# A change to a kernel

A Trainium2 kernel in Tile. Each change is traced through the code before it is run; then its result is given, and at the end why.

## The inputs

From the reference program:

~~~python
D_MODEL = 1024
BATCH = 1
SEQ = 1024
DEPTH = 1
MLA_HEADS = 8
MLA_Q_LORA = 256
MLA_KV_LORA = 128
MLA_NOPE = 64
MLA_ROPE = 32
MLA_V = 64
ROPE_THETA = 10000.0
Q_BLOCK = 128
GDN_HEADS = 4
GDN_DK = 128
GDN_DV = 128
GDN_CONV = 5
GDN_CHUNK = 64
D_FF = 4 * D_MODEL
EPS = 1e-6
MLA_WIDTH = MLA_HEADS * MLA_V
GDN_QK = GDN_HEADS * GDN_DK
GDN_WIDTH = GDN_HEADS * GDN_DV
GDN_QKV = 2 * GDN_QK + GDN_WIDTH
IN_SPLITS = (MLA_Q_LORA, MLA_KV_LORA, MLA_ROPE, GDN_QKV,
             GDN_HEADS, GDN_HEADS, GDN_HEADS, GDN_HEADS,
             GDN_WIDTH, D_MODEL, D_MODEL)
D_IN = (MLA_Q_LORA + MLA_KV_LORA + MLA_ROPE + GDN_QKV + 4 * GDN_HEADS
        + GDN_WIDTH + 2 * D_MODEL)
kernel_name = "hybrid_mla_gdn_gated_merge_encoder"
_drawn_inputs = setup_inputs
def setup_inputs(seed: int = 0) -> dict:
    key = jax.random.key(seed)
    ks = jax.random.split(key, 24)
    f32 = jnp.float32
    def nrm(k, shape, fan_in):
        return jax.random.normal(k, shape, f32) * (fan_in ** -0.5)
    def gain(k, shape):
        return 1.0 + 0.01 * jax.random.normal(k, shape, f32)
    x = jax.random.normal(ks[0], (BATCH, SEQ, D_MODEL), f32)
    offset = jax.random.randint(ks[1], (BATCH, 1), 0, 1024, dtype=jnp.int32)
    positions = (jnp.arange(SEQ, dtype=jnp.int32)[None, :] + offset).astype(jnp.int32)
    a_f = jax.random.uniform(ks[10], (DEPTH, GDN_HEADS), f32, 1.0, 16.0)
    a_b = jax.random.uniform(ks[11], (DEPTH, GDN_HEADS), f32, 1.0, 16.0)
    dt_f = jnp.exp(jax.random.uniform(ks[12], (DEPTH, GDN_HEADS), f32, math.log(1e-3), math.log(1e-1)))
    dt_b = jnp.exp(jax.random.uniform(ks[13], (DEPTH, GDN_HEADS), f32, math.log(1e-3), math.log(1e-1)))
    return {
        "x": x,
        "positions": positions,
        "norm1_w": gain(ks[2], (DEPTH, D_MODEL)),
        "w_in": nrm(ks[3], (DEPTH, D_MODEL, D_IN), D_MODEL),
        "q_norm_w": gain(ks[4], (DEPTH, MLA_Q_LORA)),
        "w_uq": nrm(ks[5], (DEPTH, MLA_Q_LORA, MLA_HEADS * (MLA_NOPE + MLA_ROPE)), MLA_Q_LORA),
        "kv_norm_w": gain(ks[6], (DEPTH, MLA_KV_LORA)),
        "w_ukv": nrm(ks[7], (DEPTH, MLA_KV_LORA, MLA_HEADS * (MLA_NOPE + MLA_V)), MLA_KV_LORA),
        "conv_w": nrm(ks[8], (DEPTH, GDN_CONV, GDN_QKV), GDN_CONV),
        "a_log_f": jnp.log(a_f),
        "dt_bias_f": dt_f + jnp.log(-jnp.expm1(-dt_f)),
        "a_log_b": jnp.log(a_b),
        "dt_bias_b": dt_b + jnp.log(-jnp.expm1(-dt_b)),
        "gdn_norm_w": gain(ks[9], (DEPTH, GDN_DV)),
        "w_proj_a": nrm(ks[14], (DEPTH, MLA_WIDTH, D_MODEL), MLA_WIDTH),
        "w_proj_b": nrm(ks[15], (DEPTH, GDN_WIDTH, D_MODEL), GDN_WIDTH),
        "w_out": nrm(ks[16], (DEPTH, D_MODEL, D_MODEL), D_MODEL),
        "norm2_w": gain(ks[17], (DEPTH, D_MODEL)),
        "w_ff1": nrm(ks[18], (DEPTH, D_MODEL, D_FF), D_MODEL),
        "w_ff2": nrm(ks[19], (DEPTH, D_FF, D_MODEL), D_FF),
        "final_norm_w": gain(ks[20], (D_MODEL,)),
    }
def setup_inputs(seed=0):
    import zlib
    import numpy as np
    out = dict(_drawn_inputs(seed))
    spreads = {}
    factors = {'norm1_w': 8.0,
     'q_norm_w': 29.255,
     'kv_norm_w': 32.392,
     'a_log_b': 4.549,
     'gdn_norm_w': 38.088,
     'norm2_w': 37.686,
     'final_norm_w': 35.236}
    for name, (base, spread) in spreads.items():
        noise = np.random.default_rng([zlib.crc32(name.encode()), seed]).standard_normal(out[name].shape)
        drawn = base * np.exp(spread * noise) if base else spread * noise
        out[name] = __import__('jax').numpy.asarray(drawn.astype(out[name].dtype))
    for name, factor in factors.items():
        out[name] = (out[name] * factor).astype(out[name].dtype)
    return out
~~~

## The kernel

This version passes the check below. Parts that the changes do not touch are left out, as marked.

~~~python
import math
from contextlib import ExitStack
import numpy as np
import concourse.bass as bass
import concourse.tile as tile
from concourse import mybir
from concourse._compat import with_exitstack
from concourse.masks import make_identity
F32 = mybir.dt.float32
F32R = mybir.dt.float32r
I32 = mybir.dt.int32
AF = mybir.ActivationFunctionType
ALU = mybir.AluOpType
AX = mybir.AxisListType
PSUM = bass.MemoryType.PSUM
DRAM = bass.MemoryType.DRAM
D = 1024
S = 1024
DFF = 4096
NH = 8
H = 4
C = 128
N = S // C
EPS = 1e-6
SCALE = 1.0 / math.sqrt(96.0)
# ... lines 26 to 32 stand in the diff
NUNIT = 32
NFILL = 5
HQ = 1
DQ = 5
class Mem:
    def __init__(self, pool, tag, n):
        self.pool, self.tag, self.n = pool, tag, n
        self.live, self.k, self.peak = 0, 0, 0
    def alloc(self, r=False):
        self.live += 1
        self.k += 1
        self.peak = max(self.peak, self.live)
        assert self.live <= self.n, "no room"
        t = self.pool.tile([128, 1024], F32R if r else F32, tag=self.tag,
                           name=f"{self.tag}{self.k}", bufs=self.n)
        return Buf(self, t, r)
    def pair(self):
        return self.alloc(True), self.alloc(True)
class Buf:
    def __init__(self, mem, t, r):
        self.mem = mem
        self.r = t if r else None
        self.ap = t.bitcast(F32) if r else t
    def free(self):
        self.mem.live -= 1
def bc(ap, n):
    return ap.unsqueeze(2).to_broadcast([ap.shape[0], ap.shape[1], n])
def bcm(ap, n):
    return ap.unsqueeze(1).to_broadcast([ap.shape[0], n, ap.shape[1]])
@with_exitstack
def block_kernel(ctx: ExitStack, tc: tile.TileContext, xT, pos, cpar, gpar, w_in, w_uq, w_ukv,
                 w_proj, w_out, w_ff1, w_ff2, out, dbg=None):
    nc = tc.nc
    V, G, A, T = nc.vector, nc.gpsimd, nc.scalar, nc.tensor
    cp = ctx.enter_context(tc.tile_pool(name="cp", bufs=1))
# ... lines 68 to 70 left out
    dr = ctx.enter_context(tc.tile_pool(name="dr", bufs=1, space=DRAM))
    def dump(name, ap):
        if dbg is not None and name in dbg:
            nc.sync.dma_start(dbg[name], ap)
    up = ctx.enter_context(tc.tile_pool(name="up", bufs=1))
    mem, fill = Mem(up, "u", NUNIT), Mem(up, "f", NFILL)
    bp = ctx.enter_context(tc.tile_pool(name="bp", bufs=1))
    sp = ctx.enter_context(tc.tile_pool(name="sp", bufs=1))
    def big(name):
        return bp.tile([128, 4096], F32, tag="b", name=name)
    def pa(name):
        return psA.tile([128, 1024], F32, tag="A", name=name)
    def pb(name):
        return psB.tile([128, 512], F32, tag="B", name=name)
    ident = cp.tile([128, 128], F32, name="ident")
    make_identity(nc, ident)
    ones = cp.tile([128, 128], F32, name="ones")
    V.memset(ones, 1.0)
    par = cp.tile([128, cpar.shape[1]], F32, name="par")
    nc.sync.dma_start(par, cpar)
    gp = cp.tile([64, 2], F32, name="gp")
    nc.sync.dma_start(gp, gpar)
    N1, N2, NF, QN, KVN, GN, CW, FREQ, PHI = 0, 8, 16, 24, 26, 27, 28, 88, 89
    def pcol(i):
        return par[:, i:i + 1]
    eps_t = cp.tile([128, 4], F32, name="eps_t")
    V.memset(eps_t[:, 0:1], EPS)
    V.memset(eps_t[:, 1:2], 128.0 * EPS * EPS)
    V.memset(eps_t[:, 2:3], 1.0)
    def wtile(src, name, eng=None):
        raw = wp.tile([128, 1024], F32, tag="wraw", name=f"{name}_r", bufs=3)
        nc.sync.dma_start(raw, src)
        hi = wp.tile([128, 1024], F32R, tag="whi", name=f"{name}_h", bufs=2)
        A.copy(hi, raw)
        lo = wp.tile([128, 1024], F32R, tag="wlo", name=f"{name}_l", bufs=2)
        (eng or V).tensor_tensor(lo, raw, hi.bitcast(F32), ALU.subtract)
        return hi, lo
# ... lines 108 to 111 left out
    def mm3(ps, w, k0, xs):
        n = len(xs)
        for k, x in enumerate(xs):
            wk = w[0][:, (k0 + k) * 128:(k0 + k + 1) * 128]
            mm_pass(ps, wk, x[0].r, k == 0, False)
            mm_pass(ps, wk, x[1].r, False, False)
        for k, x in enumerate(xs):
            mm_pass(ps, w[1][:, (k0 + k) * 128:(k0 + k + 1) * 128], x[0].r, False, k == n - 1)
# ... lines 120 to 123 left out
        ps = pa(name)
# ... lines 125 to 130 left out
    def ln_exp_table(after):
        pre = A.preload_act_table_set("natural_log_exp_and_others")
        tc.add_manual_dep(pre.ins, after.ins.name, nosync, reason="table")
        def before(ins):
            tc.add_manual_dep(ins.ins, pre.ins.name, nosync, reason="table")
        return before
    def rsqrt(dst, ps, scale, eps, m, t, after=None, eng=V):
        before = ln_exp_table(after) if after is not None else lambda ins: None
        before(A.activation(dst, ps, AF.Ln, bias=eps, scale=scale))
        A.activation(dst, dst, AF.Exp, scale=-0.5)
        A.activation(t, dst, AF.Square)
        A.activation(m, ps, AF.Identity, bias=eps, scale=scale)
        if eng is V:
            V.scalar_tensor_tensor(t, t, -0.5, m, ALU.mult, ALU.mult)
            V.scalar_tensor_tensor(dst, t, 1.5, dst, ALU.add, ALU.mult)
        else:
            eng.tensor_tensor(t, t, m, ALU.mult)
            eng.tensor_scalar(t, t, -0.5, 1.5, ALU.mult, ALU.add)
            eng.tensor_tensor(dst, dst, t, ALU.mult)
    cnt = [0]
    def half(name):
        cnt[0] += 1
        return sp.tile([128, 512], F32, tag="s", name=f"{name}{cnt[0]}", bufs=4)
    def rsqrt_bc(dst, ps, scale, eps, after=None, eng=V):
        for i, sl in enumerate(HS):
            rsqrt(dst.ap[:, sl], ps[:, sl], scale, eps, half("m"), half("t"),
                  None if i else after, eng)
    w0, xt = [], []
    nw = par[:, N1:N1 + 8]
    for k in range(8):
        if k < 2:
            raw = wp.tile([128, 1024], F32, tag="wraw", name=f"wi{k}_r", bufs=3)
            w0.append(raw)
            w3, src = (x.rearrange("p (k c) -> p k c", k=8) for x in (raw, w_in[k]))
            parts = (slice(0, 2), slice(2, 8))
            nc.sync.dma_start(w3[:, parts[0]], src[:, parts[0]])
        xt.append(mem.alloc())
        nc.sync.dma_start(xt[k].ap, xT[k * 128:(k + 1) * 128, :])
        if k < 2:
            nc.sync.dma_start(w3[:, parts[1]], src[:, parts[1]])
            for ks in parts:
                V.tensor_tensor(w3[:, ks], w3[:, ks], bc(nw[:, ks], 128), ALU.mult)
    pz = [pa("ps_z0"), pa("ps_z1")]
    for i, k in [(i, k) for k in range(K0) for i in range(2)] + \
            [(i, k) for i in range(2) for k in range(K0, 8)]:
        mm_pass(pz[i], w0[i][:, k * 128:(k + 1) * 128], xt[k].ap, k == 0, k == 7)
    psn = [pb("ps_n1a"), pb("ps_n1b")]
    acc = fill.alloc()
    for k in range(8):
        sq = acc if k == 0 else fill.alloc()
        last = A.activation(sq.ap, xt[k].ap, AF.Square)
        if 0 < k < 7:
            V.tensor_tensor(acc.ap, acc.ap, sq.ap, ALU.add)
            sq.free()
    with tc.high_priority(1000):
        for i, t in enumerate((acc, sq)):
            for sl, ps in zip(HS, psn):
                T.matmul(ps, ones, t.ap[:, sl], start=i == 0, stop=i == 1)
    acc.free()
    sq.free()
    r1 = fill.alloc()
    for i in range(2):
        rsqrt(r1.ap[:, HS[i]], psn[i], 1.0 / D, eps_t[:, 0:1], half("m"), half("t"),
              None if i else last)
    zb = big("ZB")
    zb = [zb[:, 0:1024], zb[:, 1024:2048]]
    for ps, z in zip(pz, zb):
        V.tensor_tensor(z, ps, r1.ap, ALU.mult)
    xs = []
    for k in range(8):
        xn = fill.alloc()
        V.scalar_tensor_tensor(xn.ap, xt[k].ap, pcol(N1 + k), r1.ap, ALU.mult, ALU.mult)
        h, l = mem.pair()
# ... lines 204 to 221 stand in the diff
            z = zt.ap
        c = CW + ch * 5
        A.activation(dst, z, AF.Copy, scale=pcol(c + 2))
        for t in (0, 1, 3, 4):
            o = t - 2
            d0, d1 = max(0, -o), S - max(0, o)
            V.scalar_tensor_tensor(dst[:, d0:d1], z[:, d0 + o:d1 + o], pcol(c + t),
# ... lines 229 to 239 stand in the diff
            pst = pb(f"ps_st{h}_{q}")
            for n in range(4):
                o = (q * 4 + n) * C
                T.transpose(pst[:, n * C:(n + 1) * C], src.ap[:, o:o + C], ident)
# ... lines 244 to 374 stand in the diff
            for n in range(4):
# ... lines 376 to 447 stand in the diff
        ps = pa(name)
        for i, t in enumerate(tiles):
            for sl in HS:
                sq = half("q")
                last = A.activation(sq, t.ap[:, sl], AF.Square)
                T.matmul(ps[:, sl], ones, sq, start=i == 0, stop=i == count - 1)
        r = fill.alloc()
        rsqrt_bc(r, ps, 1.0 / dim, eps_t[:, 0:1], last, G)
        res = []
        for i, t in enumerate(tiles):
            G.tensor_scalar(t.ap, t.ap, pcol(wcol + i), 1.0, ALU.mult, ALU.mult)
            G.tensor_tensor(t.ap, t.ap, r.ap, ALU.mult)
            hh, ll = mem.pair()
            split(hh, ll, t.ap, G)
            t.free()
# ... lines 463 to 518 stand in the diff
        for p0, b0, j0 in ((64, i * 16, 0), (0, 32 + i * 16, 64)):
            p = slice(p0, p0 + 64)
            A.dma_start(odv[p], d_gc[b0:b0 + 16, j0:j0 + 64].unsqueeze(0)
                              .to_broadcast([64, 16, 64]))
            V.tensor_tensor(odv[p], bc(st[p, i_gc, b0:b0 + 16], 64), odv[p], ALU.add)
            A.activation(odv[p], odv[p], AF.Exp, scale=-1.0)
            for e in range(2):
# ... lines 526 to 543 stand in the diff
        xf, x2_ = (xx.ap.rearrange("p (t b c) -> p t b c", t=2, b=8)[:, i] for i in range(2))
        tt = tx.ap.rearrange("p (t b c) -> p t b c", t=2, b=8)[:, 0]
        G.memset(zf[hi, :, lo], 0.0)
        G.memset(zb[lo, :, hi], 0.0)
        for f in range(2):
            p = slice(f * 64, (f + 1) * 64)
            A.dma_start(xf[p], d_xv[0, f][:, bs])
            A.dma_start(zb[p, :, p], d_xv[1, f][:, bs])
        of = OFv[g // 2][:, (g % 2) * 8:(g % 2 + 1) * 8]
        ptz, ptx = pb(f"ptz{g}"), pb(f"ptx{g}")
        for b in range(8):
            o = slice(b * 64, (b + 1) * 64)
            T.transpose(ptz[lo, o], xf[lo, b, :], ident[lo, lo])
            T.matmul(ptz[hi, o], xf[hi, b, :], ident[hi, hi], start=True, stop=True)
            T.matmul(ptx[hi, o], zb[hi, b, hi], ident[hi, hi], start=True, stop=True)
        pz3 = ptz.rearrange("p (b c) -> p b c", b=8)
        A.copy(zf[lo, :, lo], pz3[lo])
        V.tensor_copy(zf[hi, :, hi], pz3[hi])
        A.copy(x2_[hi], ptx.rearrange("p (b c) -> p b c", b=8)[hi])
        pt1 = pb(f"pt1{g}")
        for b in range(8):
            o = slice(b * 64, (b + 1) * 64)
            T.matmul(pt1[lo, o], of[hi, b, :], zf[hi, b, hi], start=True, stop=True)
            T.matmul(pt1[hi, o], of[lo, b, :], zb[lo, b, lo], start=True, stop=True)
        V.tensor_tensor(tt, pt1.rearrange("p (b c) -> p b c", b=8), bc(st[:, i_r, bs], 64), ALU.mult)
        pt2 = pb(f"pt2{g}")
        for b in range(8):
            o = slice(b * 64, (b + 1) * 64)
            T.matmul(pt2[lo, o], xf[lo, b, :], tt[lo, b, :], start=True, stop=True)
            T.matmul(pt2[hi, o], x2_[hi, b, :], tt[hi, b, :], start=True, stop=True)
        p23 = pt2.rearrange("p (b c) -> p b c", b=8)
        A.mul(zf[lo, :, hi], p23[lo], -1.0)
        A.mul(zb[hi, :, lo], p23[hi], -1.0)
        V.tensor_tensor(zf, zf, bc(st[:, i_be, bs], 128), ALU.mult)
# ... lines 578 to 592 stand in the diff
    KST, VST = [mem.alloc() for _ in range(H)], [mem.alloc() for _ in range(H)]
    for h in range(H):
        nc.sync.dma_start(VST[h].ap, d_vs[h])
        nc.sync.dma_start(KST[h].ap, d_ks[h])
    def nh(lst, n, h):
        return lst[h].ap[:, n * C:(n + 1) * C]
    KQ = []
    for n2 in range(N // 2):
        psq = pa(f"ps_kq{n2}")
        for n in (2 * n2, 2 * n2 + 1):
            cs = slice(n * C, (n + 1) * C)
            for h in range(H):
                o = (n % 2) * 512 + h * 128
                T.matmul(psq[:, o:o + 128], kT[h].ap[:, cs], qT[h].ap[:, cs], start=True, stop=True)
        t = mem.alloc()
        rcol = st[:, i_r, 0:32].rearrange("p (h n) -> p n h", h=H)[:, 2 * n2:2 * n2 + 2, :]
        V.tensor_tensor(t.ap.rearrange("p (n h c) -> p n h c", n=2, h=H),
                        psq.rearrange("p (n h c) -> p n h c", n=2, h=H),
                        rcol.unsqueeze(3).to_broadcast([128, 2, H, C]), ALU.mult)
        KQ.append(t)
    OT = [mem.alloc().ap for _ in range(H)]
    state = [None, None]
    hsl = [slice(h * 128, (h + 1) * 128) for h in range(H)]
    prep = {}
    def scan_prep(step, d):
        n = step if d == 0 else N - 1 - step
        cs = slice(n * C, (n + 1) * C)
        t0 = fill.alloc()
# ... lines 621 to 623 left out
        nc.sync.dma_start(arv, src.unsqueeze(0).to_broadcast([128, H, C]))
        if step:
            A.activation(qs, ar, AF.Exp)
        sg = 1 if d == 0 else -1
        G.affine_select(out=arv, in_=arv, pattern=[[0, H], [sg, C]], base=0,
                        channel_multiplier=-sg, compare_op=ALU.is_ge, fill=-1e6)
        if step:
            for h in range(H):
                G.tensor_tensor(qs[:, hsl[h]], qs[:, hsl[h]], qT[h].ap[:, cs], ALU.mult)
        for h in range(H):
            c = d * 32 + h * N + n
            ins = A.activation(ar[:, hsl[h]], ar[:, hsl[h]], AF.Exp, bias=st[:, i_gc, c:c + 1])
            if step == 0:
                before(ins)
        V.tensor_tensor(ar, ar, KQ[n // 2].ap[:, (n % 2) * 512:(n % 2 + 1) * 512], ALU.mult)
        prep[step, d] = t0, ar, qs
    def st_k(c):
# ... lines 641 to 643 left out
        if step:
            pk = pb(f"ps_k{d}_{n}")
            for h in range(H):
                T.matmul(pk[:, hsl[h]], kT[h].ap[:, cs], state[d][:, hsl[h]], start=True, stop=True)
            for h in range(H):
                V.scalar_tensor_tensor(c["R"][:, hsl[h]], pk[:, hsl[h]],
                                       st[:, i_cw, cols[h]:cols[h] + 1], nh(VST, n, h),
                                       ALU.mult, ALU.add)
    def st_v(c):
        step, d, n, cs, cols = c["key"]
        Zd = ZF if d == 0 else ZB
        pv = pb(f"ps_v{d}_{n}")
        for h in range(H):
            T.matmul(pv[:, hsl[h]], Zd[h][:, n, :], c["R"][:, hsl[h]] if step else nh(VST, n, h),
# ... lines 658 to 660 left out
        if step < N - 1:
# ... lines 662 to 750 left out
    def attn_out(h, qp):
# ... lines 752 to 756 left out
        for kg in range(2):
            for k in range(4):
                kb = kg * 4 + k
# ... lines 760 to 788 left out
    before = ln_exp_table(last)
# ... lines 790 to 883 left out
        for _ in q:
# ... lines 885 to 919 left out
        ps = pa(f"ps_w{m}")
# ... lines 921 to 931 left out
        A.activation(a.r, Y[m], AF.Copy, scale=pcol(N2 + m))
# ... lines 933 to 985 left out
    for mp in range(4):
# ... lines 987 to 990 left out
        w2.append((a.r, b.r))
    xsq, r3 = mem.alloc(), mem.alloc()
    def finish(sl, n):
        ps = pb(f"ps_n3{n}")
        T.matmul(ps[:, 0:n], ones, xsq.ap[:, sl], start=True, stop=True)
        rsqrt(r3.ap[:, sl], ps[:, 0:n], 1.0 / D, eps_t[:, 0:1], half("m")[:, 0:n], half("t")[:, 0:n])
# ... lines 997 to 1003 left out
    for t0, t1 in PIECES:
        sl, n = slice(t0, t1), t1 - t0
        for m in range(8):
            wh, wl = w2[m // 2]
            ps = pb(f"ps_y{m}_{t0}")
            for j, (w, i) in enumerate(((wh, 0), (wh, 1), (wl, 0))):
                for k in range(4):
                    o = ((m % 2) * 4 + k) * 128
                    x = us[NG - 1][k][i].r
                    T.matmul(ps[:, 0:n], w[:, o:o + 128], x[:, sl], start=j + k == 0,
                             stop=j == 2 and k == 3)
            V.tensor_tensor(Y[m][:, sl], ps[:, 0:n], Y[m][:, sl], ALU.add)
            if m == 0:
                A.activation(xsq.ap[:, sl], Y[m][:, sl], AF.Square)
            else:
                sq = half("q")
                A.activation(sq[:, 0:n], Y[m][:, sl], AF.Square)
                (G if m < 6 else V).tensor_tensor(xsq.ap[:, sl], xsq.ap[:, sl], sq[:, 0:n], ALU.add)
# ... lines 1022 to 1024 left out
    for _ in rest:
        pass
    if dbg is not None:
        print("peak", mem.peak, "live", mem.live)
# ... lines 1029 to 1032 left out
def _layout(i):
    f = np.float32
    a = {}
    a["xT"] = np.ascontiguousarray(np.asarray(i["x"])[0].T)
    a["pos"] = np.ascontiguousarray(np.asarray(i["positions"])[0])
# ... lines 1038 to 1040 left out
    cpar[:, 0:8] = np.asarray(i["norm1_w"])[0].reshape(8, 128).T
    cpar[:, 8:16] = np.asarray(i["norm2_w"])[0].reshape(8, 128).T
    cpar[:, 16:24] = np.asarray(i["final_norm_w"]).reshape(8, 128).T
    cpar[:, 24:26] = np.asarray(i["q_norm_w"])[0].reshape(2, 128).T
    cpar[:, 26] = np.asarray(i["kv_norm_w"])[0]
    cpar[:, 27] = np.asarray(i["gdn_norm_w"])[0]
    cpar[:, 28:88] = np.asarray(i["conv_w"])[0].T.reshape(12, 128, 5).transpose(1, 0, 2).reshape(128, 60)
    cpar[64:128, 88] = np.tile(inv, 4)
    cpar[64:96, 89] = math.pi / 2
    cpar[96:112, 89] = math.pi
    a["cpar"] = cpar
    gpar = np.empty((64, 2), f)
    for c, (n0, n1) in enumerate((("dt_bias_f", "dt_bias_b"), ("a_log_f", "a_log_b"))):
        gpar[:, c] = np.repeat(np.concatenate([np.asarray(i[n0])[0], np.asarray(i[n1])[0]]), N)
    a["gpar"] = gpar
    w = np.asarray(i["w_in"])[0]
    misc = np.zeros((D, 128), f)
    misc[:, 0:16] = w[:, 1952:1968]
    misc[:, 64:96] = w[:, 384:416]
# ... lines 1060 to 1068 stand in the diff
        o = uq[:, h * 96:(h + 1) * 96]
        nope, r1, r2 = o[:, 0:64], o[:, 64:80], o[:, 80:96]
        cols += [r1, r2, r2, r1, nope] if h % 2 else [nope, r1, r2, r2, r1]
    a["w_uq"] = np.ascontiguousarray(_blocks(np.concatenate(cols, 1)).reshape(2, 4, 128, 256)
                                     .transpose(0, 2, 1, 3).reshape(2, 128, 1024))
    ukv = np.asarray(i["w_ukv"])[0].reshape(128, NH, 2, 64)
    a["w_ukv"] = np.ascontiguousarray(ukv.transpose(0, 2, 1, 3).reshape(128, 1024))
    a["w_proj"] = np.concatenate([_blocks(np.asarray(i["w_proj_a"])[0]),
                                  _blocks(np.asarray(i["w_proj_b"])[0])], 2)
    a["w_out"] = _blocks(np.asarray(i["w_out"])[0])
    a["w_ff1"] = _blocks(np.asarray(i["w_ff1"])[0])
    f2 = np.asarray(i["w_ff2"])[0].reshape(8, 4, 128, 4, 2, 128)
    a["w_ff2"] = np.ascontiguousarray(f2.transpose(0, 3, 2, 4, 1, 5).reshape(32, 128, 1024))
    return {k: np.ascontiguousarray(v) for k, v in a.items()}
_ORDER = ["xT", "pos", "cpar", "gpar", "w_in", "w_uq", "w_ukv", "w_proj", "w_out", "w_ff1", "w_ff2"]
def kernel(**inputs):
# ... lines 1085 to 1090 left out
    out = nc.dram_tensor("outT", (D, S), F32, kind="ExternalOutput").ap()
# ... lines 1092 to 1094 left out
    return np.ascontiguousarray(r.results[0]["outT"].T)[None]
~~~

## The check

Each version is built for the chip and then run in the instruction-level simulator with its race detector on. The run must end, and the outputs must be finite and agree with the reference within bounds. A version can fail by a data race, a semaphore race, a deadlock, NaN or inf, wrong values, a read of memory that it has not written, or a refusal by the build. The simulator fills memory that was never written with NaN and refuses most reads of bytes that still belong to an earlier tile. Tile gives a tile its slot at its first write; tiles of one tag take their slots in the order in which the code first writes them, while other ready work may be reordered; a deadlock over slots is found when the kernel is built.

## Change 1, to the kernel above

~~~diff
--- before.py
+++ after.py
@@ -26,7 +26,7 @@
 GMIN = -120.0
 MAGIC = 12582912.0
 HALF = 512
-ZAT = 12
+ORDER = "kkmkklrGGGGstvvvvicgSSSSgcQQgQQgQQgQQggKKKKVVVVggggoozgzgzgzgqqqqgggg"
 PIECES = tuple((i, i + 256) for i in range(0, S, 256))
 K0 = 5
 LEAD, LAG = 3, 1
@@ -204,18 +204,15 @@
         split(h, l, xn.ap, G if k % 2 else V)
         xn.free()
         xs.append((h, l))
-    wi = [0]
-    def z_tile():
-        i = wi[0]
-        wi[0] += 1
+    def z_tile(i):
         if i < 2:
             return zb[i]
         w = wtile(w_in[i], f"wi{i}", G)
         ps = pa(f"ps_z{i}")
         mm3(ps, w, 0, xs)
         return ps
-    def conv_tile(dst, ch, slow=False):
-        z = z_tile()
+    def conv_tile(dst, i, ch, slow=False):
+        z = z_tile(i)
         if slow:
             zt = fill.alloc()
             A.copy(zt.ap, z)
@@ -229,11 +226,13 @@
                                    dst[:, d0:d1], ALU.mult, ALU.add)
         if slow:
             zt.free()
-        A.activation(dst, dst, AF.Silu)
+        return A.activation(dst, dst, AF.Silu)
     kT = [mem.alloc() for _ in range(H)]
     kn = cp.tile([128, 32], F32, name="kn")
     d_ks = dr.tile([H, 128, 1024], F32, name="d_ks")
     d_vs = dr.tile([H, 128, 1024], F32, name="d_vs")
+    kn_last, vl, vT, qT, Gv, OFv, ZF, ZB, tabs, wts = [], [], {}, {}, {}, {}, [], [], [], {}
+    late = [None]
     def stack(src, h, dram):
         t = fill.alloc()
         for q in range(2):
@@ -244,131 +243,133 @@
             A.copy(t.ap[:, HS[q]], pst)
         A.dma_start(dram[h], t.ap)
         return t
-    def k_tile(h, slow=False):
-        conv_tile(kT[h].ap, 4 + h, slow)
+    def s_k(h):
+        conv_tile(kT[h].ap, h, 4 + h)
         t = stack(kT[h], h, d_ks)
         for n in range(N):
             ins = A.activation(t.ap[:, n * C:(n + 1) * C], t.ap[:, n * C:(n + 1) * C], AF.Square,
                                accum_out=kn[:, h * N + n:h * N + n + 1])
         t.free()
-        return ins
-    for h in range(2):
-        k_tile(h)
-    r1.free()
-    for t in xt:
-        t.free()
-    ps = z_tile()
-    zm = mem.alloc()
-    A.copy(zm.ap, ps)
-    d_misc = dr.tile([16, 1024], F32, name="d_misc")
-    G.dma_start(d_misc, zm.ap[0:16, :])
-    for h in range(2, H):
-        last = k_tile(h)
-    vl1, vl2 = mem.alloc(), mem.alloc()
+        kn_last[:] = [ins]
+        if h == 1:
+            r1.free()
+            for t in xt:
+                t.free()
+    zm, d_misc = [], dr.tile([16, 1024], F32, name="d_misc")
+    def s_m(_):
+        ps = z_tile(4)
+        zm.append(mem.alloc())
+        A.copy(zm[0].ap, ps)
+        G.dma_start(d_misc, zm[0].ap[0:16, :])
     (i_gc, i_be, i_r, i_kd, i_cw, i_br, i_a, i_b, i_c, i_s0, i_s1, i_s2) = range(12)
-    def L(i, p=slice(0, 64), c=slice(None)):
-        t = vl1 if i < 8 else vl2
-        return t.ap.rearrange("p (q c) -> p q c", q=8)[p, i % 8, c]
-    G.dma_start(L(i_a), d_misc[0:8, :].rearrange("r (n c) -> (r n) c", c=C))
-    G.dma_start(L(i_b), d_misc[8:16, :].rearrange("r (n c) -> (r n) c", c=C))
-    A.activation(L(i_be), L(i_b), AF.Sigmoid)
-    ta, tb, tcc, hor = L(i_a), L(i_b), L(i_c), L(i_s0)
-    V.tensor_scalar(ta, ta, gp[:, 0:1], None, ALU.add)
-    V.scalar_tensor_tensor(tb, ta, -1.0, ta, ALU.mult, ALU.max)
-    A.activation(tb, tb, AF.Exp, scale=-1.0)
-    V.tensor_scalar(tcc, tb, 2.0, None, ALU.add)
-    V.reciprocal(tcc, tcc)
-    V.tensor_tensor(tb, tb, tcc, ALU.mult)
-    V.tensor_tensor(tcc, tb, tb, ALU.mult)
-    V.tensor_scalar(hor, tcc, 1.0 / 17.0, None, ALU.mult)
-    for d in (15, 13, 11, 9, 7, 5, 3):
-        V.scalar_tensor_tensor(hor, hor, 1.0 / d, tcc, ALU.add, ALU.mult)
-    V.scalar_tensor_tensor(hor, hor, 1.0, tb, ALU.add, ALU.mult)
-    V.tensor_scalar(ta, ta, 0.0, None, ALU.max)
-    V.scalar_tensor_tensor(ta, hor, 2.0, ta, ALU.mult, ALU.add)
     sm = cp.tile([64, 4], F32, name="sm")
-    A.activation(sm[:, 0:1], gp[:, 1:2], AF.Exp)
-    V.tensor_scalar(sm[:, 0:1], sm[:, 0:1], -1.0, None, ALU.mult)
-    V.tensor_scalar(ta, ta, sm[:, 0:1], GMIN, ALU.mult, ALU.max)
-    lo32, hi32, rev = slice(0, 32), slice(32, 64), slice(None, None, -1)
-    V.tensor_tensor_scan(L(i_gc, lo32), ones[lo32, :], L(i_a, lo32), 0.0, ALU.mult, ALU.add)
-    V.tensor_tensor_scan(L(i_gc, hi32, rev), ones[hi32, :], L(i_a, hi32, rev), 0.0,
-                         ALU.mult, ALU.add)
     rk = cp.tile([128, 64], F32, name="rk")
     rt = cp.tile([128, 64], F32, name="rt")
-    rsqrt(rk[:, 0:32], kn, 1.0, eps_t[:, 0:1], rt[:, 0:32], rt[:, 32:64], last)
-    V.tensor_copy(rk[:, 32:64], rk[:, 0:32])
-    psr = pb("ps_r")
-    T.transpose(psr[0:64, 0:128], rk, ident)
-    A.copy(L(i_r), psr[0:64, 0:128])
-    gc, be, rr, kd, cw, br = (L(i) for i in (i_gc, i_be, i_r, i_kd, i_cw, i_br))
-    V.tensor_copy(sm[lo32, 1:2], L(i_gc, lo32, slice(127, 128)))
-    V.tensor_copy(sm[hi32, 1:2], L(i_gc, hi32, slice(0, 1)))
-    A.activation(kd, gc, AF.Exp, scale=-1.0, bias=sm[:, 1:2])
-    V.tensor_tensor(kd, kd, rr, ALU.mult)
-    A.activation(cw, gc, AF.Exp)
-    V.scalar_tensor_tensor(cw, cw, -1.0, rr, ALU.mult, ALU.mult)
-    V.tensor_tensor(br, be, rr, ALU.mult)
-    A.activation(sm[:, 2:3], sm[:, 1:2], AF.Exp)
-    psv = pb("ps_v")
-    for i in range(6):
-        T.transpose(psv[:, i * 64:(i + 1) * 64], L(i), ident[0:64, 0:64])
     st = cp.tile([128, 6, 64], F32, name="st")
-    V.tensor_copy(st, psv[:, 0:384].rearrange("p (a b) -> p a b", a=6))
-    V.tensor_scalar(st[:, i_gc, :], st[:, i_gc, :], -1.0, None, ALU.mult)
     dg = cp.tile([64, 64], F32, name="dg")
-    V.tensor_scalar(dg, ident[0:64, 0:64], sm[:, 2:3], None, ALU.mult)
-    pse = pb("ps_e")
-    T.matmul(pse[:, 0:64], ones[0:64, :], dg, start=True, stop=True)
     egl = cp.tile([128, 64], F32, name="egl")
-    V.tensor_copy(egl, pse[:, 0:64])
-    G.tensor_copy(L(i_s0, lo32), L(i_gc, lo32))
-    V.tensor_scalar(L(i_s0, hi32), L(i_gc, hi32), -1.0, None, ALU.mult)
-    G.tensor_copy(L(i_s1, lo32), L(i_br, lo32))
-    G.tensor_copy(L(i_s1, hi32), L(i_r, hi32))
-    V.tensor_scalar(L(i_s2, lo32), L(i_r, lo32), -1.0, None, ALU.mult)
-    V.tensor_scalar(L(i_s2, hi32), L(i_br, hi32), -1.0, None, ALU.mult)
     d_vl = dr.tile([4, 64, 128], F32, name="d_vl")
-    for q, i in enumerate((i_s0, i_s1, i_s2, i_gc)):
-        G.dma_start(d_vl[q], L(i))
     sv = cp.tile([128, 3, 64], F32, name="sv")
-    G.dma_start(sv, d_vl[0:3].rearrange("q r (f a) -> (r f) q a", a=64))
-    vl1.free()
-    vl2.free()
+    lo32, hi32, rev = slice(0, 32), slice(32, 64), slice(None, None, -1)
+    def L(i, p=slice(0, 64), c=slice(None)):
+        t = vl[i // 8]
+        return t.ap.rearrange("p (q c) -> p q c", q=8)[p, i % 8, c]
+    def s_l(_):
+        vl.extend([mem.alloc(), mem.alloc()])
+        G.dma_start(L(i_a), d_misc[0:8, :].rearrange("r (n c) -> (r n) c", c=C))
+        G.dma_start(L(i_b), d_misc[8:16, :].rearrange("r (n c) -> (r n) c", c=C))
+        A.activation(L(i_be), L(i_b), AF.Sigmoid)
+        ta, tb, tcc, hor = L(i_a), L(i_b), L(i_c), L(i_s0)
+        V.tensor_scalar(ta, ta, gp[:, 0:1], None, ALU.add)
+        V.scalar_tensor_tensor(tb, ta, -1.0, ta, ALU.mult, ALU.max)
+        A.activation(tb, tb, AF.Exp, scale=-1.0)
+        V.tensor_scalar(tcc, tb, 2.0, None, ALU.add)
+        V.reciprocal(tcc, tcc)
+        V.tensor_tensor(tb, tb, tcc, ALU.mult)
+        V.tensor_tensor(tcc, tb, tb, ALU.mult)
+        V.tensor_scalar(hor, tcc, 1.0 / 17.0, None, ALU.mult)
+        for d in (15, 13, 11, 9, 7, 5, 3):
+            V.scalar_tensor_tensor(hor, hor, 1.0 / d, tcc, ALU.add, ALU.mult)
+        V.scalar_tensor_tensor(hor, hor, 1.0, tb, ALU.add, ALU.mult)
+        V.tensor_scalar(ta, ta, 0.0, None, ALU.max)
+        V.scalar_tensor_tensor(ta, hor, 2.0, ta, ALU.mult, ALU.add)
+        A.activation(sm[:, 0:1], gp[:, 1:2], AF.Exp)
+        V.tensor_scalar(sm[:, 0:1], sm[:, 0:1], -1.0, None, ALU.mult)
+        V.tensor_scalar(ta, ta, sm[:, 0:1], GMIN, ALU.mult, ALU.max)
+        V.tensor_tensor_scan(L(i_gc, lo32), ones[lo32, :], L(i_a, lo32), 0.0, ALU.mult, ALU.add)
+        V.tensor_tensor_scan(L(i_gc, hi32, rev), ones[hi32, :], L(i_a, hi32, rev), 0.0,
+                             ALU.mult, ALU.add)
+        rsqrt(rk[:, 0:32], kn, 1.0, eps_t[:, 0:1], rt[:, 0:32], rt[:, 32:64], kn_last[0])
+        V.tensor_copy(rk[:, 32:64], rk[:, 0:32])
+        psr = pb("ps_r")
+        T.transpose(psr[0:64, 0:128], rk, ident)
+        A.copy(L(i_r), psr[0:64, 0:128])
+        gc, be, rr, kd, cw, br = (L(i) for i in (i_gc, i_be, i_r, i_kd, i_cw, i_br))
+        V.tensor_copy(sm[lo32, 1:2], L(i_gc, lo32, slice(127, 128)))
+        V.tensor_copy(sm[hi32, 1:2], L(i_gc, hi32, slice(0, 1)))
+        A.activation(kd, gc, AF.Exp, scale=-1.0, bias=sm[:, 1:2])
+        V.tensor_tensor(kd, kd, rr, ALU.mult)
+        A.activation(cw, gc, AF.Exp)
+        V.scalar_tensor_tensor(cw, cw, -1.0, rr, ALU.mult, ALU.mult)
+        V.tensor_tensor(br, be, rr, ALU.mult)
+        A.activation(sm[:, 2:3], sm[:, 1:2], AF.Exp)
+        psv = pb("ps_v")
+        for i in range(6):
+            T.transpose(psv[:, i * 64:(i + 1) * 64], L(i), ident[0:64, 0:64])
+        V.tensor_copy(st, psv[:, 0:384].rearrange("p (a b) -> p a b", a=6))
+        V.tensor_scalar(st[:, i_gc, :], st[:, i_gc, :], -1.0, None, ALU.mult)
+        V.tensor_scalar(dg, ident[0:64, 0:64], sm[:, 2:3], None, ALU.mult)
+        pse = pb("ps_e")
+        T.matmul(pse[:, 0:64], ones[0:64, :], dg, start=True, stop=True)
+        V.tensor_copy(egl, pse[:, 0:64])
+        G.tensor_copy(L(i_s0, lo32), L(i_gc, lo32))
+        V.tensor_scalar(L(i_s0, hi32), L(i_gc, hi32), -1.0, None, ALU.mult)
+        G.tensor_copy(L(i_s1, lo32), L(i_br, lo32))
+        G.tensor_copy(L(i_s1, hi32), L(i_r, hi32))
+        V.tensor_scalar(L(i_s2, lo32), L(i_r, lo32), -1.0, None, ALU.mult)
+        V.tensor_scalar(L(i_s2, hi32), L(i_br, hi32), -1.0, None, ALU.mult)
+        for q, i in enumerate((i_s0, i_s1, i_s2, i_gc)):
+            G.dma_start(d_vl[q], L(i))
+        G.dma_start(sv, d_vl[0:3].rearrange("q r (f a) -> (r f) q a", a=64))
+        for t in vl:
+            t.free()
     d_rt = dr.tile([2, 128, 1024], F32, name="d_rt")
-    rte, ang, tn = mem.alloc(), mem.alloc(), mem.alloc()
     q64 = slice(64, 128)
-    pin = tn.ap.bitcast(I32)
-    nc.sync.dma_start(pin[q64], pos.unsqueeze(0).to_broadcast([64, S]))
-    an, tq = ang.ap[q64], tn.ap[q64]
-    V.tensor_copy(an, pin[q64])
-    V.tensor_scalar(an, an, par[q64, FREQ:FREQ + 1], None, ALU.mult)
-    c1 = 6.25
-    c2 = round((2 * math.pi - c1) * 4096) / 4096
-    c3 = round((2 * math.pi - c1 - c2) * 2 ** 19) / 2 ** 19
-    c4 = 2 * math.pi - c1 - c2 - c3
-    for f in (4096.0, 1.0):
-        V.tensor_scalar(tq, an, 1.0 / (2 * math.pi * f), None, ALU.mult)
-        V.tensor_scalar(tq, tq, MAGIC, None, ALU.add)
-        V.tensor_scalar(tq, tq, MAGIC, None, ALU.subtract)
-        for c in (c1, c2, c3, c4):
-            V.scalar_tensor_tensor(an, tq, -c * f, an, ALU.mult, ALU.add)
-    V.tensor_scalar(an, an, par[q64, PHI:PHI + 1], None, ALU.add)
-    V.tensor_scalar(tq, an, math.pi, 2 * math.pi, ALU.is_gt, ALU.mult)
-    V.tensor_tensor(an, an, tq, ALU.subtract)
-    lim = 3.14159250259
-    V.tensor_scalar(an, an, -lim, lim, ALU.max, ALU.min)
-    A.activation(an, an, AF.Sin)
-    G.memset(rte.ap[0:64, :], SCALE)
-    V.tensor_scalar(rte.ap[q64, :], an, SCALE, None, ALU.mult)
-    A.dma_start(d_rt[0], rte.ap)
-    A.dma_start(d_rt[1, 0:64], rte.ap[64:128])
-    A.dma_start(d_rt[1, 64:128], rte.ap[0:64])
-    rte.free()
-    tn.free()
+    ang = []
+    def s_r(_):
+        rte, tn = mem.alloc(), mem.alloc()
+        ang.append(mem.alloc())
+        pin = tn.ap.bitcast(I32)
+        nc.sync.dma_start(pin[q64], pos.unsqueeze(0).to_broadcast([64, S]))
+        an, tq = ang[0].ap[q64], tn.ap[q64]
+        V.tensor_copy(an, pin[q64])
+        V.tensor_scalar(an, an, par[q64, FREQ:FREQ + 1], None, ALU.mult)
+        c1 = 6.25
+        c2 = round((2 * math.pi - c1) * 4096) / 4096
+        c3 = round((2 * math.pi - c1 - c2) * 2 ** 19) / 2 ** 19
+        c4 = 2 * math.pi - c1 - c2 - c3
+        for f in (4096.0, 1.0):
+            V.tensor_scalar(tq, an, 1.0 / (2 * math.pi * f), None, ALU.mult)
+            V.tensor_scalar(tq, tq, MAGIC, None, ALU.add)
+            V.tensor_scalar(tq, tq, MAGIC, None, ALU.subtract)
+            for c in (c1, c2, c3, c4):
+                V.scalar_tensor_tensor(an, tq, -c * f, an, ALU.mult, ALU.add)
+        V.tensor_scalar(an, an, par[q64, PHI:PHI + 1], None, ALU.add)
+        V.tensor_scalar(tq, an, math.pi, 2 * math.pi, ALU.is_gt, ALU.mult)
+        V.tensor_tensor(an, an, tq, ALU.subtract)
+        lim = 3.14159250259
+        V.tensor_scalar(an, an, -lim, lim, ALU.max, ALU.min)
+        A.activation(an, an, AF.Sin)
+        G.memset(rte.ap[0:64, :], SCALE)
+        V.tensor_scalar(rte.ap[q64, :], an, SCALE, None, ALU.mult)
+        A.dma_start(d_rt[0], rte.ap)
+        A.dma_start(d_rt[1, 0:64], rte.ap[64:128])
+        A.dma_start(d_rt[1, 64:128], rte.ap[0:64])
+        rte.free()
+        tn.free()
     d_g = dr.tile([H, N, 2, 64, 64], F32, name="d_g")
-    Gv = []
-    for h in range(H):
+    SYs = []
+    def s_G(h):
         t = mem.alloc()
         for q in range(2):
             psg = pb(f"ps_g{h}_{q}")
@@ -376,72 +377,75 @@
                 kc = kT[h].ap[:, (q * 4 + n) * C:(q * 4 + n + 1) * C]
                 T.matmul(psg[:, n * C:(n + 1) * C], kc, kc, start=True, stop=True)
             A.copy(t.ap[:, HS[q]], psg)
-        Gv.append(t.ap.rearrange("p (n c) -> p n c", n=N))
+        Gv[h] = t.ap.rearrange("p (n c) -> p n c", n=N)
         for f in range(2):
             G.dma_start(d_g[h, :, f].rearrange("n a b -> a n b"),
                         Gv[h][f * 64:(f + 1) * 64, :, f * 64:(f + 1) * 64])
-    SY = big("SY")
-    for d in range(2):
-        G.dma_start(SY[d * 64:(d + 1) * 64, :], d_g.rearrange("h n f a b -> (h n f) (a b)"))
-    SYv = SY.rearrange("p (a b) -> p a b", a=64)
-    for q in range(4):
-        a0 = q * 16
-        sdt = mem.alloc()
-        sd, sy = sdt.ap.rearrange("p (a b) -> p a b", a=16), SYv[:, a0:a0 + 16, :]
-        V.tensor_tensor(sd, bc(sv[:, 0, a0:a0 + 16], 64), bcm(sv[:, 0, :], 16), ALU.subtract)
-        V.tensor_scalar(sd, sd, 0.0, None, ALU.min)
-        A.activation(sd, sd, AF.Exp)
-        V.tensor_tensor(sy, sy, sd, ALU.mult)
-        V.tensor_tensor(sy, sy, bc(sv[:, 1, a0:a0 + 16], 64), ALU.mult)
-        V.tensor_tensor(sy, sy, bcm(sv[:, 2, :], 16), ALU.mult)
-        G.affine_select(out=sy, in_=sy, pattern=[[1, 16], [-1, 64]], base=a0, channel_multiplier=0,
-                        compare_op=ALU.is_gt, fill=0.0)
-        sdt.free()
-    G.memset(SY[:, ::65], 1.0)
-    dump("sy0", SY)
-    krs = mem.alloc()
+    def s_s(_):
+        SY = big("SY")
+        for d in range(2):
+            G.dma_start(SY[d * 64:(d + 1) * 64, :], d_g.rearrange("h n f a b -> (h n f) (a b)"))
+        SYs.append(SY)
+        SYv = SY.rearrange("p (a b) -> p a b", a=64)
+        for q in range(4):
+            a0 = q * 16
+            sdt = mem.alloc()
+            sd, sy = sdt.ap.rearrange("p (a b) -> p a b", a=16), SYv[:, a0:a0 + 16, :]
+            V.tensor_tensor(sd, bc(sv[:, 0, a0:a0 + 16], 64), bcm(sv[:, 0, :], 16), ALU.subtract)
+            V.tensor_scalar(sd, sd, 0.0, None, ALU.min)
+            A.activation(sd, sd, AF.Exp)
+            V.tensor_tensor(sy, sy, sd, ALU.mult)
+            V.tensor_tensor(sy, sy, bc(sv[:, 1, a0:a0 + 16], 64), ALU.mult)
+            V.tensor_tensor(sy, sy, bcm(sv[:, 2, :], 16), ALU.mult)
+            G.affine_select(out=sy, in_=sy, pattern=[[1, 16], [-1, 64]], base=a0, channel_multiplier=0,
+                            compare_op=ALU.is_gt, fill=0.0)
+            sdt.free()
+        G.memset(SY[:, ::65], 1.0)
     d_kr = dr.tile([64, 1024], F32, name="d_kr")
-    G.tensor_tensor(zm.ap[q64], zm.ap[q64], an, ALU.mult)
-    A.copy(krs.ap[64:96, :], zm.ap[96:128, :])
-    A.copy(krs.ap[96:128, :], zm.ap[64:96, :])
-    G.tensor_tensor(krs.ap[q64], krs.ap[q64], zm.ap[q64], ALU.add)
-    A.dma_start(d_kr, krs.ap[q64])
-    for t in (ang, krs, zm):
-        t.free()
-    vT = [mem.alloc() for _ in range(H)]
-    for h in range(H):
-        conv_tile(vT[h].ap, 8 + h, slow=True)
-    tp = mem.alloc()
-    for j in range(1, 63):
-        m = 63 - j
-        t = tp.ap[:, 0:m * j].rearrange("p (a b) -> p a b", a=m)
-        V.tensor_tensor(t, SYv[:, j + 1:64, j:j + 1].to_broadcast([128, m, j]),
-                        SYv[:, j:j + 1, 0:j].to_broadcast([128, m, j]), ALU.mult)
-        V.tensor_tensor(SYv[:, j + 1:64, 0:j], SYv[:, j + 1:64, 0:j], t, ALU.add)
-    tp.free()
-    dump("sy1", SY)
+    def s_t(_):
+        krs = mem.alloc()
+        G.tensor_tensor(zm[0].ap[q64], zm[0].ap[q64], ang[0].ap[q64], ALU.mult)
+        A.copy(krs.ap[64:96, :], zm[0].ap[96:128, :])
+        A.copy(krs.ap[96:128, :], zm[0].ap[64:96, :])
+        G.tensor_tensor(krs.ap[q64], krs.ap[q64], zm[0].ap[q64], ALU.add)
+        A.dma_start(d_kr, krs.ap[q64])
+        for t in (ang[0], krs, zm[0]):
+            t.free()
+    def s_v(h):
+        vT[h] = mem.alloc()
+        conv_tile(vT[h].ap, 5 + h, 8 + h, slow=True)
+    def s_S(h):
+        stack(vT[h], h, d_vs).free()
+        vT[h].free()
     d_x = dr.tile([128, 64, 64], F32, name="d_x")
-    for i in range(4):
-        nc.sync.dma_start(d_x[i * 32:i * 32 + 32], SYv[i * 32:i * 32 + 32])
+    def s_i(_):
+        SYv = SYs[0].rearrange("p (a b) -> p a b", a=64)
+        tp = mem.alloc()
+        for j in range(1, 63):
+            m = 63 - j
+            t = tp.ap[:, 0:m * j].rearrange("p (a b) -> p a b", a=m)
+            V.tensor_tensor(t, SYv[:, j + 1:64, j:j + 1].to_broadcast([128, m, j]),
+                            SYv[:, j:j + 1, 0:j].to_broadcast([128, m, j]), ALU.mult)
+            V.tensor_tensor(SYv[:, j + 1:64, 0:j], SYv[:, j + 1:64, 0:j], t, ALU.add)
+        tp.free()
+        for i in range(4):
+            nc.sync.dma_start(d_x[i * 32:i * 32 + 32], SYv[i * 32:i * 32 + 32])
     d_z = dr.tile([20, 128, 1024], F32, name="d_z")
-    ng = [0]
-    def gate():
-        i = ng[0]
-        ng[0] += 1
-        ps = z_tile()
+    def s_g(i):
+        ps = z_tile(16 + i)
         t = fill.alloc()
-        ins = A.activation(t.ap, ps, AF.Silu if i < 4 else AF.Sigmoid)
+        late[0] = A.activation(t.ap, ps, AF.Silu if i < 4 else AF.Sigmoid)
         A.dma_start(d_z[i], t.ap)
         t.free()
-        return ins
     d_q = dr.tile([NH, 128, 1024], F32, name="d_q")
     d_k = dr.tile([NH // 2, 128, 1024], F32, name="d_k")
     d_v = dr.tile([8, 128, 512], F32, name="d_v")
-    def lora_norm(count, dim, wcol, name):
+    lat = {}
+    def lora_norm(z0, count, dim, wcol, name):
         tiles = []
         ps = None
         for i in range(count):
-            pz_ = z_tile()
+            pz_ = z_tile(z0 + i)
             t = fill.alloc()
             A.copy(t.ap, pz_)
             tiles.append(t)
@@ -463,56 +467,51 @@
             res.append((hh, ll))
         r.free()
         return res
-    cqn = lora_norm(2, 256, QN, "ps_cq")
-    gate()
-    for h in range(H):
-        stack(vT[h], h, d_vs).free()
-    for t in vT:
-        t.free()
-    gate()
-    ckn = lora_norm(1, 128, KVN, "ps_ck")[0]
-    tabs = [mem.alloc(), mem.alloc()]
-    for i in range(2):
-        nc.sync.dma_start(tabs[i].ap, d_rt[i])
-    for h in range(NH):
+    def s_c(i):
+        if i == 0:
+            lat[0] = lora_norm(9, 2, 256, QN, "ps_cq")
+        else:
+            lat[1] = lora_norm(11, 1, 128, KVN, "ps_ck")[0]
+    def s_Q(h):
+        if h == 0:
+            tabs.extend([mem.alloc(), mem.alloc()])
+            for i in range(2):
+                nc.sync.dma_start(tabs[i].ap, d_rt[i])
         if h % 4 == 0:
-            wq = wtile(w_uq[h // 4], f"wq{h}", G)
+            wts["q"] = wtile(w_uq[h // 4], f"wq{h}", G)
         psq = pa(f"ps_q{h}")
-        mm3(psq, wq, (h % 4) * 2, cqn)
+        mm3(psq, wts["q"], (h % 4) * 2, lat[0])
         t = fill.alloc()
         A.copy(t.ap, psq)
         G.tensor_tensor(t.ap, t.ap, tabs[h % 2].ap, ALU.mult)
         A.dma_start(d_q[h], t.ap)
         t.free()
-        if h % 2:
-            gate()
-    gate()
-    wkv = wtile(w_ukv, "wkv", G)
-    for h in range(NH // 2):
+        if h == NH - 1:
+            for t in [x for p in lat[0] for x in p] + tabs:
+                t.free()
+    def s_K(h):
+        if h == 0:
+            wts["k"] = wtile(w_ukv, "wkv", G)
         psk = pa(f"ps_kk{h}")
-        mm3(psk, wkv, h, [ckn])
+        mm3(psk, wts["k"], h, [lat[1]])
         t = fill.alloc()
         A.copy(t.ap, psk)
         A.dma_start(d_k[h], t.ap)
         t.free()
-    for kb in range(8):
-        ks = slice(kb * 128, (kb + 1) * 128)
-        psv = pb(f"ps_vv{kb}")
-        for i, (a, b) in enumerate(((0, 0), (0, 1), (1, 0))):
-            T.matmul(psv, ckn[a].r[:, ks], wkv[b][:, 512:1024], start=i == 0, stop=i == 2)
-        t = half("v")
-        A.copy(t, psv)
-        A.dma_start(d_v[kb], t)
-    for a, b in cqn + [ckn]:
-        a.free()
-        b.free()
-    for t in tabs:
-        t.free()
-    while ng[0] < ZAT:
-        gate()
+    def s_V(i):
+        for kb in (2 * i, 2 * i + 1):
+            ks = slice(kb * 128, (kb + 1) * 128)
+            psv = pb(f"ps_vv{kb}")
+            for j, (a, b) in enumerate(((0, 0), (0, 1), (1, 0))):
+                T.matmul(psv, lat[1][a].r[:, ks], wts["k"][b][:, 512:1024], start=j == 0, stop=j == 2)
+            t = half("v")
+            A.copy(t, psv)
+            A.dma_start(d_v[kb], t)
+        if i == 3:
+            for t in lat[1]:
+                t.free()
     d_gc = d_vl[3]
-    OFv = []
-    for i in range(2):
+    def s_o(i):
         od, of = mem.alloc(), mem.alloc()
         odv = od.ap.rearrange("p (b j) -> p b j", b=16)
         ofv = of.ap.rearrange("p (b j) -> p b j", b=16)
@@ -526,18 +525,18 @@
                 V.tensor_tensor(ofv[p, e * 8:(e + 1) * 8], Gv[i * 2 + e][p, :, j0:j0 + 64],
                                 odv[p, e * 8:(e + 1) * 8], ALU.mult)
             V.tensor_tensor(ofv[p], ofv[p], bc(st[p, i_br, b0:b0 + 16], 64), ALU.mult)
-        OFv.append(ofv)
+        OFv[i] = ofv
         od.free()
-    for h in range(H):
-        mem.live -= 1
+        mem.live -= 2
     d_xv = d_x.rearrange("(d b f) a c -> d f a b c", d=2, f=2)
     lo, hi = slice(0, 64), slice(64, 128)
-    ZF, ZB = [], []
-    ZFb = big("ZF")
-    def z_assemble(g):
+    ZFb = []
+    def s_z(g):
+        if g == 0:
+            ZFb.append(big("ZF"))
         bs = slice(g * 8, (g + 1) * 8)
         zb = mem.alloc()
-        ZF.append(ZFb[:, g * 1024:(g + 1) * 1024].rearrange("p (b c) -> p b c", b=8))
+        ZF.append(ZFb[0][:, g * 1024:(g + 1) * 1024].rearrange("p (b c) -> p b c", b=8))
         ZB.append(zb.ap.rearrange("p (b c) -> p b c", b=8))
         zf, zb = ZF[g], ZB[g]
         xx, tx = fill.alloc(), fill.alloc()
@@ -578,15 +577,19 @@
         V.tensor_tensor(zb, zb, bc(st[:, i_be, 32 + g * 8:40 + g * 8], 128), ALU.mult)
         xx.free()
         tx.free()
-    for g in range(4):
-        z_assemble(g)
-        gate()
-    mem.live -= 2
-    qT = [mem.alloc() for _ in range(H)]
-    for h in range(H):
-        conv_tile(qT[h].ap, h, slow=True)
-    while ng[0] < 20:
-        last = gate()
+        if g % 2:
+            mem.live -= 1
+    def s_q(h):
+        qT[h] = mem.alloc()
+        late[0] = conv_tile(qT[h].ap, 12 + h, h, slow=True)
+    steps = {"k": s_k, "m": s_m, "l": s_l, "r": s_r, "G": s_G, "s": s_s, "t": s_t, "v": s_v,
+             "S": s_S, "i": s_i, "g": s_g, "c": s_c, "Q": s_Q, "K": s_K, "V": s_V, "o": s_o,
+             "z": s_z, "q": s_q}
+    seen = dict.fromkeys(steps, 0)
+    for c in ORDER:
+        steps[c](seen[c])
+        seen[c] += 1
+    last = late[0]
     for h, l in xs:
         h.free()
         l.free()
@@ -1060,9 +1063,7 @@
     misc[:, 96:112] = w[:, 400:416]
     misc[:, 112:128] = w[:, 384:400]
     a["w_in"] = _blocks(np.concatenate(
-        [w[:, 928:1184], misc, w[:, 1184:1440], w[:, 1440:1952], w[:, 0:256], w[:, 1968:2224],
-         w[:, 256:384], w[:, 2224:1968 + 128 * (ZAT + 4)], w[:, 416:928],
-         w[:, 1968 + 128 * (ZAT + 4):4528]], 1))
+        [w[:, 928:1440], misc, w[:, 1440:1952], w[:, 0:384], w[:, 416:928], w[:, 1968:4528]], 1))
     uq = np.asarray(i["w_uq"])[0]
     cols = []
     for h in range(NH):
~~~

### Trace

1. The hunks in order.
 - Constants: `ZAT = 12` goes, the string `ORDER` arrives.
 - `z_tile(i)` and `conv_tile(dst, i, ch, slow)` take an explicit block index into `w_in`; `conv_tile` returns its Silu.
 - `k_tile` becomes `s_k`; r1 and xt (tags "f", "u") are freed at h == 1.
 - misc, gate vectors, rope table, Gram, SY, krs, v conv and inversion become `s_m`, `s_l`, `s_r`, `s_G`, `s_s`, `s_t`, `s_v`, `s_i`; `stack` of v becomes `s_S`.
 - Gates, lora norms, q, k, v projections become `s_g`, `s_c`, `s_Q`, `s_K`, `s_V`.
 - `s_o`, `s_z`, `s_q` follow, then a dispatch loop over `ORDER`.
 - `_layout` reorders the columns of `w_in`.

2. Count the letters. `ORDER` reads: kk m kk l r GGGG s t vvvv i c g SSSS g c QQg QQg QQg QQg g KKKK VVVV gggg oo z g z g z g z g qqqq gggg. Totals: k 4, m 1, l 1, r 1, G 4, s 1, t 1, v 4, i 1, c 2, S 4, Q 8, K 4, V 4, o 2, z 4, q 4. Gates: 1+1+4+1+4+4+4 = 19 by that split, yet `d_z` has 20 entries. Spelling the string out settles it: "kkmkklrGGGGstvvvvicgSSSSgcQQgQQgQQgQQggKKKKVVVVggggoozgzgzgzgqqqqgggg". After "ic" comes g (1), after SSSS g (2), then four in the QQg groups (6), one further before KKKK (7), gggg (11), four with z (15), gggg (19).

3. Question: is gate 19 ever produced? Old code: one gate after cqn (1), one after the stack frees (2), four in the q loop (6), one before wkv (7), then `while ng[0] < ZAT` up to 12, that is five, then four with z (16), then up to 20. The new string holds four letters between "VVVV" and "oo": V V V V g g g g o o. So 7+4 = 11, 15 after z, and the tail "qqqqgggg" gives 19. `s_g(i)` runs for i = 0..18 and writes `d_z[0..18]`, reading `w_in[16..34]`. Width: 4528−1968 = 2560 columns, 20 blocks, so `w_in[35]` is never used.

4. Who reads `d_z[19]`? The gates are GDN_WIDTH = 512 (4 blocks, Silu for `i < 4`) and two D_MODEL groups (16 blocks, Sigmoid). The twentieth block is the last 128 columns of the second merge gate, needed for output block m = 7. The reader lies in the omitted lines around `ps = pa(f"ps_w{m}")`; `d_z = dr.tile([20, 128, 1024]...)` is unchanged and those lines are untouched by the diff. The passing code filled 20. The count matters, so a recheck of the letters is due in the next step.

5. Recount by position in tens: "kkmkklrGGG" "Gstvvvvicg" "SSSSgcQQgQ" "QgQQgQQggK" "KKKVVVVggg" "goozgzgzgz" "gqqqqgggg". Lowercase g per ten: 0, 1, 1 ("SSSSgcQQgQ" has g at 5 and at 9, so 2), "QgQQgQQggK" has g at 2, 5, 8, 9, so 4, "KKKVVVVggg" 3, "goozgzgzgz" g at 1, 5, 7, 9, so 4, "gqqqqgggg" 5. Sum 0+1+2+4+3+4+5 = 19. The Q count: two plus one in the third ten (3), in the fourth Q at 1, 3, 4, 6, 7 (5): 8. The total of 69 characters agrees: 4+1+1+1+4+1+1+4+1+2+4+8+4+4+2+4+4 = 50, plus 19.

6. Column layout against indices. New blocks: 928:1440 is 4 (k, indices 0..3), misc 4, 1440:1952 is 5..8 (v), 0:384 is 9..11 (q lora 9, 10; kv 11), 416:928 is 12..15 (q conv), then 16..35. `s_k(h)` uses h, `s_m` 4, `s_v` 5+h, `lora_norm(9, 2,…)`, `lora_norm(11, 1,…)`, `12 + h`, `16 + i`. Every index matches, and `w_in[0]`, `w_in[1]` remain the k blocks preloaded as `wi0`, `wi1`.

7. Names before reads. `s_l` reads `kn_last[0]` after four `s_k`. `s_t` needs `ang[0]` from r and `zm[0]` from m: in order. `s_i` reads `SYs[0]` after s. `s_S(h)` follows all v. `s_Q` needs `lat[0]` from the first c; `s_K`, `s_V` need `lat[1]` from the second. `s_o` uses `Gv`, `st`, `d_gc = d_vl[3]`, all written. `ln_exp_table(last)` gets `late[0]`, the last gate's instruction. Nothing is unbound; `qT`, `vT`, `Gv`, `OFv` as dicts serve `[h]` indexing, and the printed readers index them that way.

8. Weight tags: `wts["q"]` at h = 0 is a "whi"/"wlo" pair with bufs=2. Between h = 0 and h = 3 only `g` at one place calls `wtile` (after QQ), which takes the second slot; at h = 4 the new `wq` follows two gates since the first. After QQ g QQ g, gate two takes whichever slot is free first, gate one's or that of `wq`, whose last reader is h = 3, already issued. `wkv` at K: no wtile between K and the end of V. Each slot's old readers precede the new writer, so no cycle forms.

9. "u" slots. `s_o` frees `od` and drops two Gv per trip while keeping `of`; `s_z` drops one at g = 1 and at g = 3, the two `of` tiles. `vT` allocated one at a time at v, freed at S. Peak count under 32: xs 16, kT 4, then zm, vl 2; r adds 3; before xt is freed at h = 1: 16+8+4 = 28. At r: 16+4+1+3 = 24. At G: +4, rte and tn freed, 26 live; at s 27; krs 27 then 24; v 28; tp 29; c adds 4 (lat[0]) with tp freed: 32 by the first c, with vT still live. 16 xs + 4 kT + 4 Gv + 4 vT + 4 = 32, equal to n. S drops 4 to 28; second c +2, tabs +2: 32. Ends at 32, `assert self.live <= self.n` holds. After Q: 26; V: 24; o: up to 26 and down; z: 4 zb; q 4. Room exists.

10. Effect of the missing gate. `d_z` is a DRAM tile and block 19 has no writer. The reader of gate block 19 is in the left-out lines, but the tensor keeps its 20 entries and merge needs all 16 Sigmoid blocks for 8 output tiles. A load of `d_z[19]` then touches memory that was never written, which the simulator fills with NaN. Whether the first report is an uninitialised read or the NaN itself is the only open point; the tile framework also sees a tile partly written, with no write to that region.

11. Forecast: indices, tags and room close, the tightest at 32 of 32. The certain fault is 19 gates for 20 blocks, on every schedule. It should show first as a read of memory never written, with NaN in the output as the next likeliest form.

Verdict before the run: it reads memory that it has not written, or goes out of bounds (chance of passing: 5 in 100).

### Result

The version produced NaN or inf.

~~~text
NonfiniteError: d_z_270 has 131072 nan elements, 100%
~~~

## Trying a fix

Steps 3 and 10 found this fault. In the message, `d_z_270` is `d_z`, and 131072 is 128 * 1024, one whole block. With 19 letters `g`, that is likely `d_z[19]`. The run between `VVVV` and `oo` needs its fifth gate, as `ZAT = 12` gave.

~~~diff
--- before.py
+++ after.py
@@ -27,5 +27,5 @@
 MAGIC = 12582912.0
 HALF = 512
-ORDER = "kkmkklrGGGGstvvvvicgSSSSgcQQgQQgQQgQQggKKKKVVVVggggoozgzgzgzgqqqqgggg"
+ORDER = "kkmkklrGGGGstvvvvicgSSSSgcQQgQQgQQgQQggKKKKVVVVgggggoozgzgzgzgqqqqgggg"
 PIECES = tuple((i, i + 256) for i in range(0, S, 256))
 K0 = 5
~~~

Twenty calls of `s_g` now fill `d_z[0]` to `d_z[19]` from `w_in[16]` to `w_in[35]`, the last of the 36 blocks. The added gate takes one "f" tile and frees it at a point where 24 "u" tiles are live, so the peak stays at 32 of 32. The build already passed with the same tags in the same pattern. The remaining risk is a wrong value or a race that the NaN hid in the reordered steps. Chance of passing: 91 in 100.

The patched version passed the check.

The run confirms that the twentieth gate cures the fault within the build's slots and without a reported race; the patched version was not run on a chip. The edit gives up no part of the change. It adds no ordering of its own beyond one gate's work. The printed code shows that `d_z[19]` had no writer. That this was the block read rests on a reader in left-out lines; the pass supports it. The peak of 32 was counted, not printed by the run.

## Why change 1 failed

The check's rule decides the case: memory that was never written holds NaN, whatever the schedule. The removed code was protected by its counter `ng`. The loops `while ng[0] < ZAT` and `while ng[0] < 20` filled whatever the gates placed by hand had left open. `ORDER` has no such bound, so its letters alone fix how many blocks are written. A chip would be harmed too (not run): nothing ever computes that gate, so its reader would take whatever DRAM held.

The trace in hindsight. The forecast was right about the cause: steps 3 and 5 decided it by the count of gates. One ordering was wrong. Step 11 says it "should show first as a read of memory never written, with NaN in the output as the next likeliest form"; the run reported NaN, found in `d_z` itself. The counts of steps 2, 3, 5 and 9 recompute. The reader in steps 4 and 10, including m = 7, rested on left-out lines, and no run names it. The patched version, which differs by one letter, also settles the doubts over room, tags and indices.

To carry over. When explicit loops and `while` counters are replaced by a schedule string, count the calls that the string makes of each step and the blocks that each call writes, and check that every block read later is written. Here one `g` writes one of the 20 blocks of `d_z`, while one `V` writes two of the 8 blocks of `d_v`.
